# A change to a kernel

A Trainium2 kernel in raw Bass. Each change is traced through the code before it is run; then its result is given, and at the end why.

## The inputs

From the reference program:

~~~python
D_MODEL = 2048
BATCH = 1
SEQ = 256
DEPTH = 1
HEAD_DIM = 128
GRID_W = 64
Q_BLOCK = 128
A_Q_HEADS = 8
A_KV_HEADS = 2
A_GROUP = A_Q_HEADS // A_KV_HEADS
B_HEADS = 8
WIN_ROWS_MAX = 8
WIN_COLS = 16
A_WIDTH = A_Q_HEADS * HEAD_DIM
B_WIDTH = B_HEADS * HEAD_DIM
MIX_WIDTH = A_WIDTH + B_WIDTH
A_KV_WIDTH = A_KV_HEADS * HEAD_DIM
IN_WIDTH = A_WIDTH + 2 * A_KV_WIDTH + 3 * B_WIDTH
D_FF = 4 * D_MODEL
PLE_DIM = 256
ROPE_THETA = 10000.0
ROPE_AXIS_DIM = HEAD_DIM // 2
NORM_EPS = 1e-6
CTX_LEN = 256
D_CONV = D_MODEL // 2
CONV_WIDTH = 31
CONV_PAD = (CONV_WIDTH - 1) // 2
D_HGRN = D_MODEL // 2
HGRN_HEAD_DIM = 128
HGRN_HEADS = D_HGRN // HGRN_HEAD_DIM
HGRN_CHUNK = 64
D_FF_2 = 4 * D_MODEL
N_MOD = 6
EPS = 1e-6
D_IN = 5 * D_HGRN + 2 * D_CONV + 2 * D_MODEL
_drawn_inputs = setup_inputs
def setup_inputs(seed=0):
    out = dict(first_inputs(seed))
    for name, value in second_inputs(seed + 1).items():
        if name != "x":
            out[name + "_2"] = value
    return out
def setup_inputs(seed=0):
    import zlib
    import numpy as np
    out = dict(_drawn_inputs(seed))
    spreads = {}
    factors = {'q_norm': 3.73,
     'k_norm': 3.203,
     'pre_ple_norm': 5.635,
     'ctx_2': 8.0,
     'c_ctx_2': 8.0,
     'b_mod_2': 3.637,
     'norm_pre_mix_2': 5.952,
     'norm_post_mix_2': 7.9,
     'norm_pre_mlp_2': 6.643,
     'norm_post_mlp_2': 7.849,
     'conv_dw_b_2': 64.0,
     'conv_ln_g_2': 64.0,
     'conv_ln_b_2': 200.0,
     'hgrn_lb_logits_2': 8.0,
     'hgrn_norm_g_2': 8.0}
    for name, (base, spread) in spreads.items():
        noise = np.random.default_rng([zlib.crc32(name.encode()), seed]).standard_normal(out[name].shape)
        drawn = base * np.exp(spread * noise) if base else spread * noise
        out[name] = __import__('jax').numpy.asarray(drawn.astype(out[name].dtype))
    for name, factor in factors.items():
        out[name] = (out[name] * factor).astype(out[name].dtype)
    return out
~~~

## The kernel

This version passes the check below. Parts that the changes do not touch are left out, as marked.

~~~python
from contextlib import ExitStack
import numpy as np
import concourse.bass as bass
from concourse import mybir
ALU = mybir.AluOpType
ACT = mybir.ActivationFunctionType
F32 = mybir.dt.float32
F32R = mybir.dt.float32r
I8 = mybir.dt.int8
AX_X = mybir.AxisListType.X
P = 128
T = 256
TH = T // P
D = 2048
KT = D // P
NCH = 512
HD = 128
GRID = 64
ROWS = T // GRID
# ... lines 20 to 27 left out
DH = 1024
# ... lines 29 to 32 left out
NMOD = 6
# ... lines 34 to 49 left out
        _n += _rows
NCOL = _n
NCOL_MB = NCOL - 128
LB0 = COL["hgrn_lb_logits_2"]
# ... lines 54 to 60 stand in the diff
NORMS = ["norm0", "norm1", "norm2"] + MODS
POSTS = ["post0", "post1", "post2", "post3", "post4"]
ROOTS = ["norm0", "post0", "norm1", "normc", "post1", "norm2", "post2", "norm3", "post3", "norm4", "post4"]
RMS = {k: n for n, k in enumerate(ROOTS)}
WHOLE = {k: n for n, k in enumerate(("norm0", "norm1", "normc", "post1", "norm2"))}
def shape_constants():
# ... lines 67 to 84 left out
    split = []
    for m in LEVELS:
        first = np.array([b + i for b in range(0, P, 2 * m) for i in range(m)])
        mid = q // (2 * m) * (2 * m) + m
        second = q >= mid
        fwd = np.where(second, (j >= mid) & (j <= q), (j > q) & (j < mid))
        bwd = np.where(second, (j >= mid) & (j < q), (j >= q) & (j < mid))
# ... lines 92 to 103 stand in the diff
        masks.append((s // (2 * m) == tt // (2 * m)) & ((s % (2 * m) < m) != (tt % (2 * m) < m)))
    masks.append(s == tt)
    sums = np.concatenate([x.astype(np.float32) for x in sums], 1)
    masks = np.concatenate([x.astype(np.float32) for x in masks], 1)
    early = np.concatenate([rope, colmask], 1)
    return {"k_small": small, "k_early": np.ascontiguousarray(early),
            "k_sums": np.ascontiguousarray(sums), "k_masks": np.ascontiguousarray(masks)}
def build(nc, I, out):
    ctx = ExitStack()
    with ctx:
# ... lines 114 to 116 left out
        def at(name, shape, dt, offset):
            size = int(np.prod(shape[1:])) * (1 if dt == I8 else 4)
            assert offset + size <= limit, (name, offset + size, limit)
            return nc.alloc_sbuf_tensor_at(name, shape, dt, offset=offset)
# ... lines 121 to 125 left out
        def sem(name):
            return ctx.enter_context(nc.semaphore(name))
        K = 1024
# ... lines 129 to 137 left out
        hhi_at = cursor[0]
# ... lines 139 to 151 left out
        sums = sb("sums", [P, N_SUMS, P], F32)
        sums_r = at("sums_r", [P, N_SUMS, P], F32R, lev_at)
        masks = sb("masks", [P, len(LEVELS) + 1, P], I8)
        tcol_at = cursor[0]
# ... lines 156 to 196 left out
        bias_rows = nc.dram_tensor("bias_rows", (GRID, NB), F32, kind="Internal").ap()
        qkT = at("qkT", [P, 26, T], F32, hhi_at)
        prob = at("prob", [P, 2, TH, T], F32, hhi_at + 26 * K)
        probT = [at("probT0", [P, TH, T], F32, hhi_at + 30 * K), at("probT1", [P, TH, T], F32, work_at + 52 * K)]
        prob2 = at("prob2", [P, TH, T], F32, work_at + 54 * K)
        PB = [prob[:, 0], prob[:, 1], prob2[:]]
        gqk = at("gqk", [P, NA * HD], F32, hhi_at)
        g2 = at("g2", [P, 2, HD], F32, hhi_at + 14 * K)
        rota = at("rota", [P, 2, SET * HD], F32, hhi_at + 8 * K)
# ... lines 206 to 208 left out
        S0 = at("S0", [P, 2, DH], F32, work_at + 40 * K)
        lb = at("lb", [P, 2, DH], F32, work_at + 48 * K)
        mask_rows = at("mask_rows", [P, len(LEVELS) + 1, P], F32, xhi_at)
        rows5 = at("rows5", [P, 5, TH, DH], F32, work_at)
        RV, RF, RQ, RG = 0, 1, 3, 4
# ... lines 214 to 220 left out
        ulo = at("ulo", [P, HH, T], F32R, res_at + 8 * K)
        lnm = at("lnm", [P, T], F32, work_at + 56 * K)
        GW = NCH
# ... lines 224 to 230 stand in the diff
        cross = at("cross", [P, 2, 2, 2, P], F32, hlo_at + 4 * K)
        kD = at("kD", [P, 2, 2, T], F32, hlo_at + 8 * K)
        qD = at("qD", [P, 2, 2, T], F32, hlo_at + 12 * K)
        dec = [at("dec%d" % n, [P, 2, 4, 2 * TH, P // 2], F32, a + 8 * K) for n, a in enumerate((whi_at, wlo_at))]
# ... lines 235 to 240 left out
                return x.rearrange("p (r c) -> p r c", c=GRID)[:, :, a + off:GRID - b + off]
            return x[:, (a + off) * GRID:T + (off - b) * GRID]
        scratch = nc.dram_tensor("x_mid", (P, TH, D), F32, kind="Internal").ap()
# ... lines 244 to 257 stand in the diff
        TB = [4, 5]
        MB = 6
        landed = [sem(f"landed{i}") for i in range(NSLOT)]
        hi_done = sem("hi_done")
        lo_done = sem("lo_done")
        pe_done = sem("pe_done")
# ... lines 264 to 324 left out
        st_out = sem("st_out")
        spill = sem("spill")
        sums_in = sem("sums_in")
        sig_done = sem("sig_done")
# ... lines 329 to 335 stand in the diff
        lf_lo = sem("lf_lo")
        e_done = sem("e_done")
        d_done = sem("d_done")
        qk_done = sem("qk_done")
# ... lines 340 to 375 left out
        S = {}
# ... lines 377 to 407 left out
        plan = {}
# ... lines 409 to 477 left out
        def slots(table, first, n=8):
# ... lines 479 to 491 left out
        block = ctx.enter_context(nc.Block())
        @block.sync
        def _(sp):
# ... lines 495 to 497 left out
            def vector_loads(first, last):
                for gi, group in list(enumerate(VEC_GROUPS))[first:last]:
                    r = 0
                    for name, rows in group if gi else ():
                        dst = vecs[r:r + rows, gi, :]
# ... lines 503 to 508 left out
                        elif name in ("c_2", "c_ctx_2"):
                            src = I[name].rearrange("(b p) -> b p", p=ROWS_OF) if name == "c_ctx_2" else I[name][0].rearrange("(b p) -> b p", p=ROWS_OF)
                            dst = vecs[r:r + rows, gi, 0:ROWS_OF]
                        else:
                            src = I[name][0].rearrange("(b p) -> b p", p=P)
                        sp.dma_start(dst, src).then_inc(vec_in, 16)
                        r += rows
            def bias_rows_out():
                sp.dma_start(bias_rows, bass.AP(I["rel_pos_bias"].tensor, 0, [[0, GRID], [1, NB]])).then_inc(bias_copied, 16)
            def head_gains():
                for n, name in enumerate(("q_norm", "k_norm")):
                    sp.dma_start(g2[:, n], bass.AP(I[name].tensor, 0, [[0, P], [1, HD]])).then_inc(gqk_in, 16)
# ... lines 521 to 531 left out
            def bias_load(n):
# ... lines 533 to 535 left out
                dst = bm[GRID * (r % 2):GRID * (r % 2) + GRID, r // 2, h].rearrange("p (a b) -> p a b", a=ROWS)
                sp.dma_start(dst, src).then_inc(bias_in, 16)
# ... lines 538 to 552 left out
            def mod_load(q):
# ... lines 554 to 561 left out
                width = NMOD * D
# ... lines 563 to 608 left out
        def _(act):
            def split(p, s):
# ... lines 611 to 613 left out
                if not (isinstance(p, int) and p < NSLOT):
                    act.wait_ge(pe_done, p - (NSLOT - 1))
                nc.scalar.activation(whi[:, s % NSLOT], raw[:, s % NSLOT], ACT.Copy).then_inc(hi_done, 1)
            def chunk(p, evac=None, n=8, s=0, extra=(), held=0):
# ... lines 618 to 622 left out
                if evac:
                    act.wait_ge(pe_done, p + n)
# ... lines 625 to 631 left out
            def plain_high(k, g, gain, dst):
                t0 = TG[k][0]
                act.wait_ge(t_done, t0 + g + 1)
                for j in range(2):
                    ins = nc.scalar.activation(dst[:, 2 * g + j], ps[:, TB[(t0 + g) % 2], j * T:(j + 1) * T], ACT.Copy,
                                               scale=gain[:, 2 * g + j:2 * g + j + 1])
# ... lines 638 to 654 left out
            def c_repeated():
                act.wait_ge(vec_in, 16 * sum(len(g) for g in VEC_GROUPS[1:]))
                gi = [g[0][0] for g in VEC_GROUPS].index("c_2")
                nc.scalar.activation(c_part[:].rearrange("p (q j) -> p q j", j=STACK), vecs[:, gi, 0:ROWS_OF].unsqueeze(2).to_broadcast([P, ROWS_OF, STACK]),
                                     ACT.Copy).then_inc(c_exp, 1)
            def c_exps():
                act.wait_ge(vec_cols, 2)
                nc.scalar.activation(c_part[:], cols[:, COL["c_2"]:COL["c_2"] + 128], ACT.Exp, scale=-1.0).then_inc(c_exp, 1)
# ... lines 663 to 676 left out
            def evac_scaled(dst, col, g, k):
                def f():
                    act.wait_ge(rstd_done, RMS[k] + 1)
                    for th in range(TH):
                        ins = nc.scalar.activation(dst[:, th, bass.ds(col, NCH)], ps[:, bank(g) + th], ACT.Copy,
                                                   scale=stat[:, 8 + th:9 + th])
# ... lines 683 to 696 left out
            act.wait_ge(pe_done, plan["o"][0])
            t0 = TG["attention"][0]
            act.wait_ge(rope_done, 4)
            def turn_out(g):
                act.wait_ge(t_done, t0 + g + 1)
                nc.scalar.activation(qkT[:, 2 * g:2 * g + 2], ps[:, TB[(t0 + g) % 2]].rearrange("p (a b) -> p a b", a=2), ACT.Copy,
                                     scale=float(HD) ** -0.25).then_inc(t_free, 1)
# ... lines 704 to 719 left out
            def out_hi(i):
                act.wait_ge(o_done, i + 1)
                nc.scalar.activation(xhi[:, HEAD_KT[i]], ps[:, 6 + i % 2, 0:T], ACT.Copy).then_inc(o_hi, 1)
# ... lines 723 to 741 left out
            def p_high():
                t0 = TG["ple"][0]
                act.wait_ge(t_done, t0 + 1)
                nc.scalar.activation(hhi[:, 0:2], ps[:, TB[t0 % 2]].rearrange("p (a b) -> p a b", a=2), ACT.Copy).then_inc(t_hi, 1)
# ... lines 746 to 761 left out
            def mlp(k, u0, scale, extras):
                p0, g0 = plan[k]
                t0 = TG[k][0]
                for i in range(NSB):
                    for j, (kind, c) in enumerate(SEQ):
# ... lines 767 to 773 left out
                        def relu(c=c, i=i, g=g):
# ... lines 775 to 777 left out
                            for th in range(TH):
                                ins = nc.scalar.activation(rrow[:, th], ps[:, bank(g) + th], ACT.Relu,
                                                           scale=stat[:, 8 + th:9 + th] if scale else 1.0)
# ... lines 781 to 794 left out
            def context_scale():
                act.wait_ge(rstd_done, RMS["normc"] + 1)
                nc.scalar.activation(trow[:, 0], trow[:, 0], ACT.Copy, scale=stat[:, 8:9]).then_inc(S["xn", "normc"], 1)
            def mod_high(k, g, dst, gain, shift):
# ... lines 799 to 804 left out
                for j in range(2):
                    kt = 2 * g + j
                    ins = nc.scalar.activation(tcol[:, g % 2, j], ps[:, TB[(t0 + g) % 2], j * T:(j + 1) * T], ACT.Identity,
                                               scale=gain[:, kt:kt + 1], bias=shift[:, kt:kt + 1])
                ins.then_inc(t_free, 1)
                act.wait_ge(t_free, t0 + g + 1)
                nc.scalar.activation(dst[:, 2 * g:2 * g + 2], tcol[:, g % 2], ACT.Copy).then_inc(t_hi, 1)
# ... lines 812 to 825 left out
            def gate_row_in(n, dst):
# ... lines 827 to 829 left out
                act.dma_start(dst[:], row_scratch[n].partition_broadcast(P)).then_inc(gb_out, 16)
# ... lines 831 to 833 left out
            def sums_load():
                act.wait_ge(m_turned, n_mlp1_units)
                act.dma_start(sums[:].rearrange("p a b -> p (a b)"), I["k_sums"]).then_inc(sums_in, 16)
            def post1_gain():
                act.wait_ge(pe_done, plan["ctx"][0])
# ... lines 839 to 851 left out
            def ctx_decay(n):
                act.wait_ge(cs_done, n + 1)
                nc.scalar.activation(lfc[n // 2][:, :, n % 2 * NCH:(n % 2 + 1) * NCH], ps[:, TB[0]:TB[0] + 2], ACT.Exp).then_inc(cs_exp, 1)
# ... lines 855 to 861 stand in the diff
                    act.wait_ge(ss_done, 2 * WHOLE["norm2"] + 2)
                plain_high("norm2", g, gain2, hhi)
            ctx_slots = {1: post1_gain, 3: lambda: post1_square(0), 4: lambda: post1_square(1),
# ... lines 865 to 875 left out
            def gate_out(c, g):
# ... lines 877 to 880 left out
                for th in range(TH):
                    ins = nc.scalar.activation(sig[:, th], ps[:, bank(g) + th], ACT.Sigmoid, scale=stat[:, 8 + th:9 + th])
# ... lines 883 to 897 left out
            def first_row(k):
                act.wait_ge(rstd_done, RMS[k] + 1)
                nc.scalar.activation(xs[:, 0], res[:, 0], ACT.Copy, scale=stat[:, 8:9]).then_inc(S["xn", k], 1)
# ... lines 901 to 910 left out
            def mask_rows_in():
                act.wait_ge(pe_done, plan["x2"][0])
# ... lines 913 to 929 left out
            def gain_load(hg):
                if hg:
                    act.wait_ge(gain_done, hg)
                act.dma_start(ngain[:], I["hgrn_norm_g_2"][0, hg * GW:(hg + 1) * GW].partition_broadcast(P)).then_inc(ng_in, 16)
            def cast_sums():
                act.wait_ge(cs_done, 4)
                nc.scalar.activation(sums_r[:], sums[:], ACT.Copy).then_inc(sums_cast, 1)
# ... lines 937 to 966 left out
            def centre_taps(half):
                act.wait_ge(t_free, tu + 2 * half + 2)
                for ct in range(4 * half, 4 * half + 4):
                    w = COL["conv_dw_w_2a"] + TAPS // 2 * HH + ct
                    nc.scalar.activation(yT[:, ct], uT[:, ct], ACT.Identity, scale=cols[:, w:w + 1],
                                         bias=cols[:, COL["conv_dw_b_2"] + ct:COL["conv_dw_b_2"] + ct + 1]).then_inc(tap_done, 1)
            g1, b1 = (col(x, HH) for x in ("conv_ln_g_2", "conv_ln_b_2"))
            def ln_means():
                act.wait_ge(ln_sum, 1)
                nc.scalar.activation(lnm[:], ps[:, 6, 0:T], ACT.Copy, scale=1.0 / DH).then_inc(ln_mean, 1)
# ... lines 977 to 979 left out
            def ln_sigmoids(half):
                act.wait_ge(ln_norm, 1)
                for c in range(4 * half, 4 * half + 4):
                    nc.scalar.activation(ysq[:, c], yT[:, c], ACT.Sigmoid, bias=b1[:, c:c + 1], scale=g1[:, c:c + 1]).then_inc(ln_s, 1)
            def ln_affine(half):
                act.wait_ge(ln_s, HH)
                for c in range(4 * half, 4 * half + 4):
                    nc.scalar.activation(yT[:, c], yT[:, c], ACT.Identity, bias=b1[:, c:c + 1], scale=g1[:, c:c + 1]).then_inc(ln_z, 1)
            def ln_high():
                act.wait_ge(ln_u, 1)
                nc.scalar.activation(uhi[:], yT[:], ACT.Copy).then_inc(c_hi, 1)
            def log_forget(hg):
                if hg:
                    act.wait_ge(pe_done, plan["pw"][0])
                else:
                    act.wait_ge(conv_done, len(TAPS_OF))
                for d in range(2):
                    nc.scalar.activation(LF[hg][:, d], rows5[:, RF + d, :, hg * GW:(hg + 1) * GW], ACT.Ln).then_inc(lf_done, 1)
            def turned_rows(pair, j):
                t = 3 * pair + j
                act.wait_ge(kt_turned, t + 1)
                if t == 0:
                    act.wait_ge(ln_cent, 1)
                if pair >= 2:
# ... lines 1004 to 1011 stand in the diff
                c = pair % 2 * 2 * HD
                nc.scalar.activation(rows5r[:, RF:RF + 2, :, pair_cols(pair)], LF[pair // 2][:, :, :, c:c + 2 * HD], ACT.Copy)\
                    .then_inc(lf_hi, 1)
            early_slots = {0: lambda: centre_taps(0), 5: lambda: u_out(2), 6: lambda: u_out(3),
                           7: lambda: centre_taps(1), 41: ln_means, 43: lambda: log_forget(0), 44: ln_squares,
                           45: lambda: turned_rows(0, 0), 52: lambda: turned_rows(0, 1), 53: lambda: ln_sigmoids(0),
                           54: lambda: ln_sigmoids(1), 55: lambda: ln_affine(0), 56: lambda: ln_affine(1),
                           57: lambda: turned_rows(0, 2), 58: lambda: forget_high(0), 60: ln_high}
# ... lines 1020 to 1025 left out
            def exp_step(pair, k):
                kind, u, h = ESTEPS[k]
                e = pair * N_E + k
                b = EBANK[e % 2]
                act.wait_ge(e_done, e + 1)
                if kind == "level":
# ... lines 1032 to 1041 stand in the diff
                    src, dst = ps[:, b], qinit[:].rearrange("p h d c -> p (h d c)")
                nc.scalar.activation(dst, src, ACT.Exp).then_inc(d_done, 1)
            def far_queries(pair):
                m = pair * N_S + N_S - 1
                act.wait_ge(qk_done, m + 1)
# ... lines 1047 to 1049 left out
                for hh in range(2):
                    for d in range(2):
                        t = P - 1 if d == 0 else 0
                        ins = nc.scalar.activation(qfar[:, hh, d], qD[:, m % 2, hh, (1 - d) * P:(2 - d) * P], ACT.Copy,
                                                   scale=qinit[:, hh, d, t:t + 1])
                ins.then_inc(far_done, 1)
            def out_squares(pair):
# ... lines 1057 to 1059 left out
                for j in range(4):
                    c = (2 * pair + j % 2) * HD
                    ins = nc.scalar.activation(rows5[:, RQ, j // 2, c:c + HD], ps[:, 6, j * HD:(j + 1) * HD], ACT.Square,
                                               accum_out=stat[:, 40 + j:41 + j])
                ins.then_inc(on_sq, 1)
            def out_scaled(pair):
                act.wait_ge(on_rstd, pair + 1)
                for j in range(4):
                    c = (2 * pair + j % 2) * HD
                    ins = nc.scalar.activation(rows5[:, RQ, j // 2, c:c + HD], ps[:, 6, j * HD:(j + 1) * HD], ACT.Copy,
                                               scale=stat[:, 44 + j:45 + j])
                ins.then_inc(oc_done, 1)
            pw0 = plan["pw"][0]
            for k in range(4):
                exp_step(0, k)
            for pair in range(NPAIR):
# ... lines 1076 to 1093 stand in the diff
                    exp_step(pair + 1, 0)
                    exp_step(pair + 1, 1)
                else:
                    act.wait_ge(qk_done, pair * N_S + 7)
                    split(pw0 + 2, 2)
                far_queries(pair)
                if more:
                    exp_step(pair + 1, 2)
                if pair:
                    out_scaled(pair - 1)
                if more:
                    exp_step(pair + 1, 3)
            out_squares(NPAIR - 1)
            def o2_high(g):
                t0 = TG["o2"][0]
                act.wait_ge(t_done, t0 + g + 1)
                nc.scalar.activation(hhi[:, HH + 2 * g:HH + 2 * g + 2], ps[:, TB[(t0 + g) % 2]].rearrange("p (a b) -> p a b", a=2),
                                     ACT.Copy).then_inc(t_hi, 1)
            def y_high(g):
                t0 = TG["y"][0]
                act.wait_ge(t_done, t0 + g + 1)
                if g == 4:
                    act.wait_ge(pe_done, plan["wo2"][0])
                nc.scalar.activation(hhi[:, 2 * g:2 * g + 2], ps[:, TB[(t0 + g) % 2]].rearrange("p (a b) -> p a b", a=2), ACT.Copy)\
                    .then_inc(t_hi, 1)
            def reload_rows():
                act.wait_ge(pe_done, plan["ho"][0])
# ... lines 1121 to 1149 left out
            def norm4_row(c):
# ... lines 1151 to 1153 left out
                nc.scalar.activation(xs[:, 0, cs], res[:, 0, cs], ACT.Copy, scale=stat[:, 10:11]).then_inc(S["xn", "norm4"], 1)
# ... lines 1155 to 1181 left out
        def _(pe):
# ... lines 1183 to 1191 left out
            def chunk(p, g, hi, lo, n=8, s=0, par=None, inserts=None, tokens=None):
                par = g if par is None else par
                pe.wait_ge(acc_free, g + 1)
                for u in range(n):
# ... lines 1196 to 1214 left out
                    products(2, hi, wlo).then_inc(pe_done, 1)
            def last_chunk(p, g, hi, lo):
# ... lines 1217 to 1223 left out
                for u in range(8 - NSLOT):
# ... lines 1225 to 1231 left out
                    products(u, 1, 2, hi, wlo).then_inc(pe_done, 1)
# ... lines 1233 to 1239 left out
                for u in range(8 - NSLOT, 8):
                    products(u, 1, 0, hi, whi)
                    products(u, 1, 1, lo, whi)
                    products(u, 1, 2, hi, wlo).then_inc(pe_done, 1)
            def turn_vectors(first, last):
                c = sum(n for group in VEC_GROUPS[:first] for _, n in group)
                for gi, group in enumerate(VEC_GROUPS[first:last], first):
                    rows = sum(n for _, n in group)
                    dst = ps[:, MB, c:c + rows] if c < NCOL_MB else ps[:, 7, 0:rows]
# ... lines 1249 to 1341 left out
            def mod_turn(q):
                m, _, v = UNITS[q]
                if q == n_mlp1_units:
                    pe.wait_ge(kt_done, 3 * NPAIR)
# ... lines 1346 to 1410 left out
            def context_sums(n):
# ... lines 1412 to 1419 left out
                far = 0 if d == 0 else 1
# ... lines 1421 to 1425 left out
            def context_state(n):
                d = n // 2
                pe.wait_ge(cs_dec, n + 1)
                if n >= 2:
                    pe.wait_ge(st_out, n - 1)
# ... lines 1431 to 1471 left out
            looped("x2", 4, first=4)
# ... lines 1473 to 1497 left out
            def row_turn(pair, j):
                t = 3 * pair + j
                if t == 0:
                    pe.wait_ge(ln_mean, 1)
                else:
                    pe.wait_ge(kt_done, t)
# ... lines 1504 to 1510 stand in the diff
                        c = (2 * pair + hh) * HD
                        ins = nc.tensor.transpose(ps[:, 7 if pair else 6, hh * T + th * P:hh * T + (th + 1) * P],
                                                  rows5[:, row, th, c:c + HD], ident)
# ... lines 1514 to 1521 left out
            def sums_step(pair, k):
                kind, u, h = ESTEPS[k]
                e = pair * N_E + k
                b = EBANK[e % 2]
                if e >= 2:
                    pe.wait_ge(d_done, e - 1)
                elif e == 1:
                    pe.wait_ge(acc_free, plan["pw"][1] + 2)
                else:
                    pe.wait_ge(sums_cast, 1)
                    pe.wait_ge(t_free, TG["u"][0] + 4)
                if k == 0:
                    pe.wait_ge(lf_lo, pair + 1)
                def parts(hh, d, th):
                    c, c2 = (2 * pair + hh) * HD, (pair % 2 * 2 + hh) * HD
                    return rows5r[:, RF + d, th, c:c + HD], LFR[pair // 2][:, d, th, c2:c2 + HD]
                if kind == "level":
                    for th in range(TH):
                        out_of = ps[:, b + th].rearrange("p (l r c) -> p l r c", l=2, r=4)
                        for d in range(2):
                            m = sums_of(u, d, th)
                            for n, w in enumerate(parts(h, d, th)):
                                ins = nc.tensor.matmul(out_of[:, :, 0:4:3] if d == 0 else out_of[:, :, 1:3], w,
                                                       sums_r[:, m:m + 2].rearrange("p l (r c) -> p l r c", r=2), start=n == 0, stop=n == 1)
                else:
                    for hh in range(2):
                        for d in range(2):
                            for n, w in enumerate(parts(hh, d, d)):
                                ins = nc.tensor.matmul(ps[:, b, (2 * hh + d) * P:(2 * hh + d + 1) * P], w,
                                                       sums_r[:, (PRE_IN, SUF_IN)[d]], start=n == 0, stop=n == 1)
                ins.then_inc(e_done, 1)
            def score_step(pair, j):
                m = pair * N_S + j
                pe.wait_ge(qk_done, m + 1)
                if m >= 2:
                    pe.wait_ge(s_free, m - 1)
                o, k = ps[:, 2 + m % 2], kD[:, m % 2]
                q = qT[pair % 2] if SSTEPS[j] == "diag" else qD[:, m % 2]
                for hh in range(2):
                    for n in range(2):
                        t = 1 - n if SSTEPS[j] == "cross" else n
                        ins = nc.tensor.matmul(o[:, (2 * hh + n) * P:(2 * hh + n + 1) * P], k[:, hh, n * P:(n + 1) * P],
                                               q[:, hh, t * P:(t + 1) * P], start=True, stop=True)
                ins.then_inc(s_done, 1)
            def out_part(pair, n):
                if n == 0:
                    pe.wait_ge(init_done, pair + 1)
                    pe.wait_ge(s_free, (pair + 1) * N_S)
                    if pair:
                        pe.wait_ge(oc_done, pair)
                th, hh = n // 2, n % 2
                c = (2 * pair + hh) * HD
                o = ps[:, 6, (th * 2 + hh) * HD:(th * 2 + hh + 1) * HD]
                terms = [((qinit, qfar)[th][:, hh, 0], S0[:, 0, c:c + HD]),
                         ((qfar, qinit)[th][:, hh, 1], S0[:, 1, c:c + HD]),
                         (sc[:, pair % 2, hh, th], rows5[:, RV, th, c:c + HD]),
                         (cross[:, pair % 2, hh, 1 - th], rows5[:, RV, 1 - th, c:c + HD])]
# ... lines 1579 to 1582 left out
            for k in range(4):
                sums_step(0, k)
            for pair in range(NPAIR):
                more = pair + 1 < NPAIR
                score_step(pair, 0)
# ... lines 1588 to 1614 stand in the diff
                if more:
                    sums_step(pair + 1, 1)
                score_step(pair, 8)
                if more:
                    sums_step(pair + 1, 2)
                    sums_step(pair + 1, 3)
            for n in range(4):
                out_part(NPAIR - 1, n)
            def o2_turn(g):
                pe.wait_ge(on_done, g + 1)
                turn_pair(TG["o2"][0] + g, rows5[:, RQ], 2 * g)
# ... lines 1626 to 1628 left out
            p0, g0 = plan["pw"]
# ... lines 1630 to 1662 left out
        def _(dve):
# ... lines 1664 to 1668 left out
            def split(p, s):
# ... lines 1670 to 1674 left out
            def chunk(p, evac=None, n=8, s=0, extra=(), held=0):
# ... lines 1676 to 1680 left out
                if evac:
                    dve.wait_ge(pe_done, p + n)
# ... lines 1683 to 1941 left out
            def scaled_row(k, src, dst):
                dve.wait_ge(rstd_done, RMS[k] + 1)
                nc.vector.tensor_scalar(dst[:, 1], src[:, 1], stat[:, 9:10], None, ALU.mult).then_inc(S["xm", k], 1)
# ... lines 1945 to 2068 left out
            def forget_low(pair):
                dve.wait_ge(lf_hi, pair + 1)
                c = slice(pair % 2 * 2 * HD, (pair % 2 + 1) * 2 * HD)
                nc.vector.tensor_tensor(LFR[pair // 2][:, :, :, c], LF[pair // 2][:, :, :, c],
                                        rows5r[:, RF:RF + 2, :, pair_cols(pair)].bitcast(F32),
# ... lines 2074 to 2083 left out
            def decay_step(pair, j):
                m, kind = pair * N_S + j, SSTEPS[j]
                b = m % 2
                if m >= 2:
# ... lines 2088 to 2116 stand in the diff
                dve.wait_ge(s_done, m + 1)
                if m:
                    dve.wait_ge(s_free, m)
# ... lines 2120 to 2123 left out
                if kind == "diag":
                    ins = nc.vector.tensor_copy(to, b)
                elif kind == "cross":
                    ins = nc.vector.tensor_copy(cross[:, pair % 2].rearrange("p h d n -> p (h d) n"), b)
                else:
                    ins = nc.vector.copy_predicated(to, masks[:, LEVELS.index(kind)].unsqueeze(1).to_broadcast([P, 4, P]), b)
                ins.then_inc(s_free, 1)
            def first_queries(pair):
                dve.wait_ge(d_done, (pair + 1) * N_E)
                dve.wait_ge(far_done, pair + 1)
                nc.vector.tensor_tensor(qinit[:], qT[pair % 2][:].rearrange("p h (d c) -> p h d c", d=2), qinit[:], ALU.mult)\
# ... lines 2135 to 2138 left out
            def out_gated(pair):
                dve.wait_ge(oc_done, pair + 1)
                dve.wait_ge(gain_done, pair // 2 + 1)
                o = rows5[:, RQ, :, pair_cols(pair)]
                nc.vector.tensor_tensor(o, o, rows5[:, RG, :, pair_cols(pair)], ALU.mult).then_inc(on_done, 1)
            for pair in range(NPAIR):
                for j in range(N_S):
# ... lines 2146 to 2148 left out
                    elif pair:
                        keep_step(pair - 1, N_S - 1)
# ... lines 2151 to 2172 left out
            def gated_by(name, first, dst, extras, add_to=None):
                p0, g0 = plan[name]
                dve.wait_ge(acc_free, g0 + 2)
                for c in range(4):
                    def f(c=c):
                        s = slice(c * NCH, (c + 1) * NCH)
                        nc.vector.tensor_tensor(dst[:, :, s], ps[:, bank(g0 + c):bank(g0 + c) + 2], dst[:, :, s], ALU.mult).then_inc(acc_free, 1)
                        if add_to is not None:
                            dve.wait_ge(acc_free, g0 + c + 3)
                            nc.vector.tensor_tensor(add_to[:, :, s], add_to[:, :, s], dst[:, :, s], ALU.add).then_inc(merged, 1)
# ... lines 2183 to 2254 left out
            def last_half(th):
# ... lines 2256 to 2259 left out
                else:
                    dve.wait_ge(pe_done, n_pieces)
# ... lines 2262 to 2280 left out
        def _(pool):
# ... lines 2282 to 2319 left out
            context_keys(1)
            def gain_rows(hg):
                pool.wait_ge(ng_in, 16 * (hg + 1))
# ... lines 2323 to 2333 stand in the diff
                need()
                nc.gpsimd.tensor_tensor(dst, a, b, ALU.add).then_inc(ln_add, 1)
            n_first = sum(ct < HH // 2 for ct, _ in TAPS_OF)
            add_tiles(0, lambda: pool.wait_ge(conv_done, n_first), yT[:, 0:2], yT[:, 2:4], ysq[:, 0:2])
            add_tiles(1, lambda: pool.wait_ge(conv_done, len(TAPS_OF)), yT[:, 4:6], yT[:, 6:8], ysq[:, 2:4])
# ... lines 2339 to 2348 stand in the diff
            rstd("post3")
            pool.wait_ge(ms_done, RMS["norm4"] + 1)
            nc.gpsimd.tensor_tensor(stat[:, 10:12], stat[:, 4:6], stat[:, 64:66], ALU.pow).then_inc(rstd_done, 1)
# ... lines 2352 to 2363 left out
def kernel(**inputs):
# ... lines 2365 to 2369 left out
    I = {name: nc.dram_tensor(name, a.shape, mybir.dt.from_np(a.dtype), kind="ExternalInput").ap()
         for name, a in arrays.items()}
    out = nc.dram_tensor("out", (1, T, D), F32, kind="ExternalOutput").ap()
# ... lines 2373 to 2375 left out
~~~

## The check

Each version is built for the chip and then run in the instruction-level simulator with its race detector on. The run must end, and the outputs must be finite and agree with the reference within bounds. A version can fail by a data race, a semaphore race, a deadlock, NaN or inf, wrong values, a read of memory that it has not written, or a refusal by the build. The simulator fills memory that was never written with NaN and refuses most reads of bytes that still belong to an earlier tile. The race detector takes semaphore waits and drains, with what follows from them, as order. Queue order serves between TensorE's matmuls and transposes, except in the row-tile case below; on another engine it does not order a compute instruction's write after an earlier compute instruction's read, whatever the distance. It also counts as data races, when nothing orders them, two engines on one PSUM bank and 32-partition quadrant, reads included; two matmuls from different row tiles of one tiling mode into one bank and quadrant; and two Pool instructions in which different Q7 cores both read or both write the same 16 partitions, the cores being counted from each operand's start partition. A wait on an engine's compute instruction covers its earlier compute instructions. Most reads of SBUF or PSUM bytes last written under another tensor's name are refused, padding included.

## Change 1, to the kernel above

~~~diff
--- before.py
+++ after.py
@@ -54,7 +54,8 @@
 STACK = 4
 ROWS_OF = P // STACK
 LEVELS = [64, 32, 16, 8, 4, 2, 1]
-N_SUMS = 2 * (len(LEVELS) - 1) + 8
+SUMMED = 5
+N_SUMS = 2 * (SUMMED - 1) + 8
 NHEAD = B_H + A_Q
 HEAD_KT = [A_Q + h for h in range(B_H)] + list(range(A_Q))
 MODS = ["normc", "norm3", "norm4"]
@@ -92,12 +93,12 @@
         split.append((fwd[:, np.concatenate([first, first + m])], bwd[:, np.concatenate([first + m, first])]))
     pre_in, suf_ex, suf_in, pre_ex = (np.broadcast_to(x, (P, P)) for x in (j <= q, j > q, j >= q, j < q))
     sums = []
-    for a in range(0, len(LEVELS) - 1, 2):
+    for a in range(0, SUMMED - 1, 2):
         for d in range(2):
             sums += [split[a][d], split[a + 1][d]]
     for d, cross in enumerate(((suf_ex, pre_in), (suf_in, pre_ex))):
         for th in range(TH):
-            sums += [split[-1][d], cross[th]]
+            sums += [split[SUMMED - 1][d], cross[th]]
     s, tt = j, q
     masks = []
     for m in LEVELS:
@@ -224,7 +225,7 @@
         LF = [at("lf0", [P, 2, TH, GW], F32, work_at + 48 * K), at("lf1", [P, 2, TH, GW], F32, hhi_at)]
         LFR = [at("lf0r", [P, 2, TH, GW], F32R, work_at + 48 * K), at("lf1r", [P, 2, TH, GW], F32R, hhi_at)]
         qT = [at("qT0", [P, 2, T], F32, work_at + 56 * K), at("qT1", [P, 2, T], F32, hhi_at + 8 * K)]
-        kT = [at("kT0", [P, 2, 2, T], F32, tcol_at), at("kT1", [P, 2, 2, T], F32, hhi_at + 10 * K)]
+        fT = [at("fT0", [P, 2, T, 2], F32, tcol_at), at("fT1", [P, 2, T, 2], F32, hhi_at + 10 * K)]
         qinit = at("qinit", [P, 2, 2, P], F32, hhi_at + 14 * K)
         qfar = at("qfar", [P, 2, 2, P], F32, ngain_at)
         sc = at("sc", [P, 2, 2, TH, P], F32, hlo_at)
@@ -244,14 +245,15 @@
         row_scratch = nc.dram_tensor("row_columns", (3, D), F32, kind="Internal").ap()
         e_scratch = nc.dram_tensor("e_mid", (P, TH, D), F32, kind="Internal").ap()
         NPAIR = HH // 2
-        ESTEPS = [("level", u, h) for u in range(4) for h in range(2)] + [("init", 0, 0)]
-        SSTEPS = ["diag"] + LEVELS + ["cross"]
+        N_U = 3
+        ESTEPS = [("level", u, h) for u in range(N_U) for h in range(2)] + [("init", 0, 0)]
+        SSTEPS = ["diag", 1, 2] + LEVELS[:SUMMED] + ["cross"]
         N_E, N_S = len(ESTEPS), len(SSTEPS)
-        PRE_IN, SUF_EX, SUF_IN, PRE_EX = (12 + 2 * k + 1 for k in (1, 0, 2, 3))
+        PRE_IN, SUF_EX, SUF_IN, PRE_EX = (8 + 2 * k + 1 for k in (1, 0, 2, 3))
         def sums_of(u, d, th):
-            return 2 * (2 * u + d) if u < 3 else 12 + 2 * (2 * d + th)
+            return 2 * (2 * u + d) if u < N_U - 1 else 8 + 2 * (2 * d + th)
         def level_of(j):
-            return (j - 1) // 2, (j - 1) % 2
+            return (j - 3) // 2, (j - 3) % 2
         def pair_cols(pair):
             return slice(2 * pair * HD, 2 * (pair + 1) * HD)
         ps = ctx.enter_context(nc.psum_tensor("ps", [P, 8, NCH], F32))
@@ -329,7 +331,6 @@
         x_f = sem("x_f")
         u_done = sem("u_done")
         lf_done = sem("lf_done")
-        k_done = sem("k_done")
         kt_turned = sem("kt_turned")
         kt_done = sem("kt_done")
         lf_hi = sem("lf_hi")
@@ -855,7 +856,7 @@
             def state_out(d):
                 for n in (2 * d, 2 * d + 1):
                     act.wait_ge(st_done, 2 * d + 2)
-                    nc.scalar.activation(S0[:, d, n % 2 * NCH:(n % 2 + 1) * NCH], ps[:, 6 + n % 2], ACT.Copy).then_inc(st_out, 1)
+                    nc.scalar.activation(S0[:, d, n % 2 * NCH:(n % 2 + 1) * NCH], ps[:, 6 + n % 2], ACT.Copy, scale=-1.0).then_inc(st_out, 1)
             gain2 = col("pre_ple_norm")
             def norm2_high(g):
                 if g == 0:
@@ -1004,8 +1005,9 @@
                     act.wait_ge(qk_done, (pair - 1) * N_S)
                     act.wait_ge(s_done, (pair - 2) * N_S + 1)
                     act.wait_ge(init_done, pair - 1)
-                dst = qT[pair % 2][:] if j == 0 else kT[pair % 2][:, j - 1]
-                nc.scalar.activation(dst, ps[:, 7 if pair else 6].rearrange("p (a b) -> p a b", a=2), ACT.Copy).then_inc(kt_done, 1)
+                dst = qT[pair % 2][:] if j == 0 else fT[pair % 2][:, :, :, j - 1]
+                nc.scalar.activation(dst, ps[:, 7 if pair else 6].rearrange("p (a b) -> p a b", a=2), ACT.Copy, scale=1.0 if j else -1.0)\
+                    .then_inc(kt_done, 1)
             def forget_high(pair):
                 act.wait_ge(kt_done, 3 * pair + 3)
                 act.wait_ge(lf_done, 2 * (pair // 2) + 2)
@@ -1032,10 +1034,10 @@
                     if pair == 0 and u < 2:
                         act.wait_ge(pe_done, plan["pw"][0])
                     elif h == 0:
-                        before = (pair, u - 2) if u >= 2 else (pair - 1, u + 2)
-                        act.wait_ge(qk_done, before[0] * N_S + 2 * before[1] + 3)
+                        before = divmod(N_U * pair + u - 2, N_U)
+                        act.wait_ge(qk_done, before[0] * N_S + 2 * before[1] + 5)
                     src = ps[:, b:b + 2].rearrange("p t (l c) -> p t l c", c=P // 2)
-                    dst = dec[u % 2][:].rearrange("p l r k c -> p k (l r) c")[:, 2 * h:2 * h + 2]
+                    dst = dec[(N_U * pair + u) % 2][:].rearrange("p l r k c -> p k (l r) c")[:, 2 * h:2 * h + 2]
                 else:
                     if pair:
                         act.wait_ge(o2_done, pair)
@@ -1076,18 +1078,15 @@
                 more = pair + 1 < NPAIR
                 if more:
                     turned_rows(pair + 1, 0)
+                    turned_rows(pair + 1, 1)
                 exp_step(pair, 4)
-                if more:
-                    turned_rows(pair + 1, 1)
-                exp_step(pair, 5)
                 if more:
                     turned_rows(pair + 1, 2)
                     forget_high(pair + 1)
-                exp_step(pair, 6)
-                exp_step(pair, 7)
+                exp_step(pair, 5)
                 if pair == 0:
                     log_forget(1)
-                exp_step(pair, 8)
+                exp_step(pair, 6)
                 if pair:
                     out_squares(pair - 1)
                 if more:
@@ -1504,7 +1503,7 @@
                 if t == 3:
                     pe.wait_ge(ln_norm, 1)
                 if j:
-                    pe.wait_ge(k_done, 2 * (pair // 2) + j)
+                    pe.wait_ge(x_f, 4)
                 row = (RQ, RF, RF + 1)[j]
                 for hh in range(2):
                     for th in range(TH):
@@ -1588,27 +1587,26 @@
                 if more:
                     row_turn(pair + 1, 0)
                 score_step(pair, 1)
-                sums_step(pair, 4)
                 if more:
                     row_turn(pair + 1, 1)
                 score_step(pair, 2)
-                sums_step(pair, 5)
+                sums_step(pair, 4)
                 if more:
                     row_turn(pair + 1, 2)
                 score_step(pair, 3)
-                sums_step(pair, 6)
+                sums_step(pair, 5)
                 if pair:
                     out_part(pair - 1, 0)
                 score_step(pair, 4)
-                sums_step(pair, 7)
                 if pair:
                     out_part(pair - 1, 1)
+                score_step(pair, 5)
+                sums_step(pair, 6)
+                if pair:
                     out_part(pair - 1, 2)
-                score_step(pair, 5)
+                score_step(pair, 6)
                 if pair:
                     out_part(pair - 1, 3)
-                sums_step(pair, 8)
-                score_step(pair, 6)
                 if more:
                     sums_step(pair + 1, 0)
                 score_step(pair, 7)
@@ -2088,29 +2086,54 @@
                     dve.wait_ge(s_done, m - 1)
                 if pair and j == 1:
                     dve.wait_ge(far_done, pair)
-                q, k = qT[pair % 2], kT[pair % 2]
+                q, f = qT[pair % 2], fT[pair % 2]
+                def gates(first, block, second):
+                    return bass.AP(f, first, [[4 * T, P], [2 * block, 2 * T // block], [second, 2]])
                 if kind == "diag":
                     dve.wait_ge(kt_done, 3 * pair + 3)
-                    nc.vector.tensor_tensor(kD[:, b], k[:, 0], k[:, 1], ALU.add).then_inc(qk_done, 1)
+                    nc.vector.scalar_tensor_tensor(out=kD[:, b], in0=f[:, :, :, 0], scalar=-2.0, in1=f[:, :, :, 1], op0=ALU.add, op1=ALU.add)\
+                        .then_inc(qk_done, 1)
+                    return
+                if kind == 1:
+                    if pair == 0:
+                        dve.wait_ge(pe_done, plan["pw"][0])
+                    twos = lambda x: x.rearrange("p h (i s) -> p (h i) s", s=2)
+                    nc.vector.tensor_scalar(twos(kD[:, b]), gates(0, 2, 3), -1.0, None, ALU.add)
+                    nc.vector.tensor_tensor(twos(qD[:, b]), twos(q[:]), gates(1, 2, 1), ALU.mult).then_inc(qk_done, 1)
+                    return
+                if kind == 2:
+                    fours = lambda x: x.rearrange("p h (i s) -> p (h i) s", s=4)
+                    kd, qd = fours(kD[:, b]), fours(qD[:, b])
+                    nc.vector.tensor_scalar(kd[:, :, 1:3], gates(2, 4, 3), -1.0, None, ALU.add)
+                    nc.vector.scalar_tensor_tensor(out=kd[:, :, 0:4:3], in0=gates(0, 4, 7), scalar=-1.0, in1=gates(2, 4, 3), op0=ALU.add, op1=ALU.mult)
+                    nc.vector.tensor_tensor(qd[:, :, 1:3], fours(q[:])[:, :, 1:3], gates(3, 4, 1), ALU.mult)
+                    dve.wait_ge(qk_done, m)
+                    nc.vector.tensor_tensor(qd[:, :, 0:4:3], fours(qD[:, 1 - b])[:, :, 0:4:3], gates(3, 4, 1), ALU.mult).then_inc(qk_done, 1)
                     return
                 u, l = level_of(j)
                 dve.wait_ge(d_done, pair * N_E + 2 * u + 2)
-                e = dec[u % 2]
+                e = dec[(N_U * pair + u) % 2]
                 if kind == "cross":
                     halves = e[:, l].rearrange("p r (h t) c -> p h t r c", t=TH)
                     two = lambda x: x.rearrange("p h (a c) -> p h a c", a=2)
                     for d in range(2):
                         far, near = slice(d * P, (d + 1) * P), slice((1 - d) * P, (2 - d) * P)
                         planes = (lambda t: halves[:, :, t, 0:4:3]) if d == 0 else (lambda t: halves[:, :, t, 1:3])
-                        nc.vector.tensor_tensor(two(kD[:, b, :, far]), two(k[:, d, :, far]), planes(d), ALU.mult)
+                        for hh in range(2):
+                            nc.vector.scalar_tensor_tensor(out=two(kD[:, b, :, far])[:, hh], in0=two(f[:, :, far, d])[:, hh], scalar=-1.0,
+                                                           in1=planes(d)[:, hh], op0=ALU.add, op1=ALU.mult)
                         ins = nc.vector.tensor_tensor(two(qD[:, b, :, near]), two(q[:, :, near]), planes(1 - d), ALU.mult)
                     ins.then_inc(qk_done, 1)
                     return
                 width = 2 * TH * P // 2
                 decays = lambda first: bass.AP(e, (4 * l + first) * width, [[8 * width, P], [kind, width // kind], [width, 2], [1, kind]])
                 blocks = lambda x: x.rearrange("p h (b s i) -> p (h b) s i", s=2, i=kind)
-                keys = bass.AP(k, 0, [[4 * T, P], [2 * kind, width // kind], [2 * T + kind, 2], [1, kind]])
-                nc.vector.tensor_tensor(blocks(kD[:, b]), keys, decays(0), ALU.mult)
+                for side in range(2):
+                    keys = bass.AP(f, side * (2 * kind + 1), [[4 * T, P], [4 * kind, width // kind], [2, kind]])
+                    nc.vector.scalar_tensor_tensor(out=blocks(kD[:, b])[:, :, side], in0=keys, scalar=-1.0, in1=decays(0)[:, :, side],
+                                                   op0=ALU.add, op1=ALU.mult)
+                if j == 3:
+                    dve.wait_ge(qk_done, m)
                 nc.vector.tensor_tensor(blocks(qD[:, b]), blocks(q[:]), decays(2), ALU.mult).then_inc(qk_done, 1)
             def keep_step(pair, j):
                 m, kind = pair * N_S + j, SSTEPS[j]
@@ -2323,11 +2346,6 @@
                 pool.wait_ge(acc_free, plan["x2"][1] + 8 + hg + 3)
                 g = rows5[:, RG, :, hg * GW:(hg + 1) * GW]
                 nc.gpsimd.tensor_tensor(g, g, ngain[:].unsqueeze(1).to_broadcast([P, TH, GW]), ALU.mult).then_inc(gain_done, 1)
-            def keys(hg):
-                for d in range(2):
-                    pool.wait_ge(lf_done, 2 * hg + d + 1)
-                    f = rows5[:, RF + d, :, hg * GW:(hg + 1) * GW]
-                    nc.gpsimd.tensor_scalar(f, f, -1.0, 1.0, ALU.mult, ALU.add).then_inc(k_done, 1)
             gain_rows(0)
             gain_rows(1)
             def add_tiles(n, need, a, b, dst):
@@ -2339,10 +2357,8 @@
             add_tiles(2, lambda: pool.wait_ge(ln_add, 2), ysq[:, 0:2], ysq[:, 2:4], ysq[:, 0:2])
             add_tiles(3, lambda: pool.wait_ge(ln_sq, 1), ysq[:, 0:4], ysq[:, 4:8], ysq[:, 0:4])
             add_tiles(4, lambda: pool.wait_ge(ln_add, 4), ysq[:, 0:2], ysq[:, 2:4], ysq[:, 0:2])
-            keys(0)
             pool.wait_ge(ln_ms, 1)
             nc.gpsimd.tensor_tensor(stat[:, 50:52], stat[:, 48:50], stat[:, 64:66], ALU.pow).then_inc(ln_pow, 1)
-            keys(1)
             for pair in range(NPAIR):
                 pool.wait_ge(on_ms, pair + 1)
                 nc.gpsimd.tensor_tensor(stat[:, 44:48], stat[:, 40:44], stat[:, 64:68], ALU.pow).then_inc(on_rstd, 1)
~~~

### Trace

1. Hunks in order.
- `SUMMED = 5`, `N_SUMS`: table of sum matrices 20 → 16; the `sums` build indices follow.
- `kT` → `fT`, `[P, 2, T, 2]`, same offsets `tcol_at` and `hhi_at + 10K`.
- `ESTEPS`, `SSTEPS`, `PRE_IN`..., `sums_of`, `level_of`: renumbered steps.
- `k_done` removed; `state_out` scaled by -1.
- `turned_rows`: q negated, f stored interleaved by direction.
- `exp_step`: `dec` index and wait; ACT order.
- `row_turn`: wait on `x_f` 4.
- PE order around scores, sums and `out_part`.
- `decay_step`: diag, levels 1 and 2, cross, other levels.
- Pool `keys` removed.

2. Sum table. `range(0, 4, 2)` gives a=0 and 2, four entries each: indices 0-7. The last loop adds four pairs, 8-15. Total 16 = 2*4+8. `sums_of(0,d)` = 0, 2; `sums_of(1,d)` = 4, 6; `sums_of(2,d,th)` = 8+2(2d+th). The pair order is suf_ex, pre_in, suf_in, pre_ex, so their offsets are 9, 11, 13, 15, as `(8 + 2 * k + 1 for k in (1, 0, 2, 3))` says. The smaller tile only frees space.

3. Step numbers. `SSTEPS` = diag, 1, 2, 64, 32, 16, 8, 4, cross: `N_S` stays 9. `level_of(3)`=(0,0) is 64 and `level_of(8)`=(2,1) is cross. `N_E` = 7, and `e = pair * N_E + k` counts on over the pairs, so `EBANK[e % 2]` keeps alternating across pairs. Masks use `LEVELS.index(kind)`, so 1 and 2 find entries 6 and 5. Diag still comes first and the other masks overwrite its off-diagonal values.

4. Sign. q is negated, keys are f-1 = -(1-f), and `S0` is negated. Scores are (-k)(-q); `qinit` and `qfar` are both negative and meet a negative `S0`. Diag: f0-2+f1 = -(k0+k1), against negative `qT`. All terms of `out_part` keep their sign.

5. Level 1 addresses. `fT` flat index is 2(hT+t)+d. `gates(0, 2, 3)`: elements 0 and 3, token 0 forward and token 1 backward, step 4, 256 times. Keys at the boundary have an empty decay product, so f-1 is right. `gates(1, 2, 1)`: 1 and 2, token 0 backward and token 1 forward: queries times their own gate, which is what `(j >= mid) & (j <= q)` and `(j >= q) & (j < mid)` give. Last element 1+1020+1 = 1022 < 1024.

6. Level 2. Keys 1 and 2 take flat 2 and 5: f0[1]-1, f1[2]-1. Keys 0 and 3 take (flat 0, 7) minus 1 times (flat 2, 5): f0[1] and f1[2], the masks' products. Queries 1, 2 times flat 3, 4. Queries 0, 3 take level 1's qD, already times f1[0] and f0[3], times f1[1] and f0[2]. Last index 7+127*8 = 1023. Every column of `kD` and `qD` is written.

7. Is the read of `qD[:, 1 - b]` ordered? `dve.wait_ge(qk_done, m)` at j=2 means step j=1 is complete. At j=3 the same slot is overwritten; `if j == 3: dve.wait_ge(qk_done, m)` covers the read at j=2, and `s_done, m - 1` covers the score of j=1. The `far_done` wait at j=1 precedes the write onto the slot that held the previous cross step (9p-1 and 9p+1 share parity). Closed.

8. Other levels and cross. Side 1 starts at 2*kind+1: token kind, backward. For kind 64 the last index is 129+768+126 = 1023. Operands have shape [P, 256/kind, kind], matching `blocks(...)[:, :, side]` and `decays(0)[:, :, side]`. Cross splits by head so each operand is [P, 2, 64]. All are fp32 in SBUF from partition 0, so the Trainium skill's VectorE hazard of two inputs starting in different quadrants is not met.

9. First-use bytes. For pair 0 level 1 writes `qD` in hlo before any `d_done` wait, so the new `pe_done` wait on `plan["pw"][0]` replaces what exp supplied. `exp_step(0, 0)` waits for the same count. Both planes of `fT` are written by turned_rows 1 and 2 before diag's `kt_done, 3 * pair + 3`. Overwriting for pair ≥ 2 follows `qk_done, (pair - 1) * N_S`.

10. `dec` reuse. Global unit U=3p+u uses dec[U%2]. The wait for U-2 is 2u'+5 in its pair; that unit's steps are j=3+2u' and 4+2u', so the count is exact. Examples: pair 0 u=2 waits 5; pair 1 u=0 waits 7 (U=1); pair 1 u=1 waits 9. The final `split(pw0 + 2, 2)` waits pair*9+7: in pair 3, U=9, 10, 11 are dec 1, 0, 1, so dec0 is last read at j=6, count 7. Exact again.

11. f rows. Pool no longer overwrites RF. The transposes read raw f and `forget_high` overwrites it only after `kt_done, 3 * pair + 3` and `lf_done`. `log_forget(1)` reads the columns of pairs 2 and 3 in iteration 0, before `forget_high(2)` in iteration 1. The lines that raise `x_f` are left out; 4 matches two directions times two chunks. No printed line still waits on `k_done`.

12. Deadlock, middle pair p. `exp_step(p,4)` now needs `qk_done` 9p+5, thus decay 4, which needs score 2 and exps 0-3 only. PE has score 2 and sums 4 before row_turn 2, and row_turn 2's `kt_done` comes from turned_rows 1, ahead of exp 4. sums 5 needs exp 3; sums 6 needs exp 4. exp 6 needs `o2_done` p, whose increment is left out; if it comes with `out_part(p-1,3)`, that lies behind score 6, and decay 6 needs exps 0-3. Decay 7 needs exps 4 and 5. `exp_step(p+1,0)` needs qk 9p+7; `far_queries` already waits 9p+9 before `exp_step(p+1,2)`. sums(p+1,1) needs exp 6. No cycle in these lines.

13. The positions in the DVE loop of `forget_low` and the output statistics are left out. `forget_high(p+1)` now sits behind decay 4 and, on the count of step 12, `out_squares(p-1)` behind decay 6. A DVE wait for them placed earlier would close a cycle; no printed line shows one.

14. PSUM. Scores stay in banks 2 and 3, turns in 7 (6 for pair 0), outputs in 6. The moved PE instructions keep their `d_done`, `kt_done` and `s_free` waits, so no bank gains an unordered reader.

15. Forecast: a pass. The riskiest new access is level 2's read of the previous step's `qD`, closed by the `qk_done` waits at j=2 and j=3. The residual risk is a deadlock through the unprinted DVE placements, then the unprinted `x_f` count.

Verdict before the run: it passes the check (chance of passing: 77 in 100).

### Result

The version passed the check. It also gave the right result on a Trainium2 chip.

## Why change 1 passed

A near version failed with a data race:

~~~text
RaceCondition: Single-core race (core 0)
WRITE(qD_137) without proper synchronization with prior op READ(hlo_55) which is PE instruction #8022, but this WRITE is only synchronized with PE instructions through #8005.
Prior Instruction I-15428 :  PE Matmult out=[dt.float32@ps_set:[[4096, 128], [1, 512]]] in=[dt.float32r@whi_50_set+3072:[[4096, 128], [1, 512]], dt.float32r@hlo_55_set+3584:[[4096, 128], [1, 128]]] start_tensor_calc=False stop_tensor_calc=False tile_size=(128, 128) tile_position=(0, 0) 
[cut]
~~~

From that version to this one:

~~~diff
--- before.py
+++ after.py
@@ -2096,4 +2096,6 @@
                     return
                 if kind == 1:
+                    if pair == 0:
+                        dve.wait_ge(pe_done, plan["pw"][0])
                     twos = lambda x: x.rearrange("p h (i s) -> p (h i) s", s=2)
                     nc.vector.tensor_scalar(twos(kD[:, b]), gates(0, 2, 3), -1.0, None, ALU.add)
@@ -2131,4 +2133,6 @@
                     nc.vector.scalar_tensor_tensor(out=blocks(kD[:, b])[:, :, side], in0=keys, scalar=-1.0, in1=decays(0)[:, :, side],
                                                    op0=ALU.add, op1=ALU.mult)
+                if j == 3:
+                    dve.wait_ge(qk_done, m)
                 nc.vector.tensor_tensor(blocks(qD[:, b]), blocks(q[:]), decays(2), ALU.mult).then_inc(qk_done, 1)
             def keep_step(pair, j):
~~~

The easiest break was pair 0's first write to `qD`. `qD` lies at `hlo_at + 12 * K`, in bytes that matmuls up to `plan["pw"][0]` still read as `hlo`. Before the change, step m=1 was level 64, and its `d_done` wait followed an exp that had waited `act.wait_ge(pe_done, plan["pw"][0])`. Level 1 now takes m=1, reads only `fT` and `qT`, and has no `d_done` wait. The added `dve.wait_ge(pe_done, plan["pw"][0])` under `if pair == 0` restores the order.

The near version lacks that wait. It also lacks the wait under `if j == 3`, which orders level 64's write of the slot after level 2's read of it; the message does not concern that wait. Its message sets WRITE(qD_137) against PE instruction #8022, a Matmult reading `hlo_55_set+3584`, while the write is ordered only through #8005. 3584 × 4 = 14336 bytes = 14 KiB, exactly `qD[:, 1]` (12 KiB plus a 2 KiB slot), and m=1 gives b=1. The message does not name the step, but it must be level 1: the next write of that slot, at j=3, waits for `d_done`, and every later one follows that wait on the same queue.

The deciding rule comes from the check and the message: a DVE write over bytes PE still reads needs a semaphore path past that PE instruction. No chip run of the near version is shown.

The trace in hindsight. No step's conclusion proves false here. Step 12 overcounts one need, without harm: decay 4 waits for `d_done` 7p+2, thus for exps 0 and 1, not 0-3. Step 9 decided it: level 1 writes `qD` before any `d_done` wait, and the new `pe_done` wait replaces what the exp supplied. It did not work out the overlapping bytes. Step 15 ranked level 2's read of the other `qD` slot as riskiest; the near run's message points instead to step 9's place.

Recounted and right: 16 sum matrices, `N_S` 9, `N_E` 7, last flat indices 1022 and 1023, and the `dec` counts 5, 7 and 9.

Step 11 rested on the unprinted `x_f` increments, and steps 12 and 13 on the unprinted `o2_done` increment and DVE placements. The pass settles those doubts for the simulator; the chip result was right too.

To carry over. When a step is moved earlier, or stops reading a producer's output, list every wait that came with that producer. Check that its first write into memory shared under another name still follows the last read of the old tensor.
